# A change to a kernel

A Trainium2 kernel in raw Bass. Each change is traced through the code before it is run; then its result is given, and at the end why.

## The inputs

From the reference program:

~~~python
D_MODEL = 1024
BATCH = 1
SEQ = 128
DEPTH = 1
DEC_BATCH = 1
DEC_SEQ = 512
PAST_LEN = 128
GRID_W = 64
CONV_WIDTH = D_MODEL // 2
DN_HEADS = 4
DN_DK = (D_MODEL // 2) // DN_HEADS
DN_DV = (D_MODEL // 2) // DN_HEADS
DN_KEY = DN_HEADS * DN_DK
DN_VAL = DN_HEADS * DN_DV
CHUNK = 64
D_FF = 2816
N_MOD = 9
EPS = 1e-6
PROJ_DIM = 3 * CONV_WIDTH + 2 * DN_KEY + 2 * DN_VAL + 4 * DN_HEADS
SPLITS = [CONV_WIDTH, 2 * CONV_WIDTH, 3 * CONV_WIDTH,
          3 * CONV_WIDTH + 2 * DN_KEY + DN_VAL,
          3 * CONV_WIDTH + 2 * DN_KEY + 2 * DN_VAL]
kernel_name = "hybrid_conv_gdn_macaron_diffusion_step"
_drawn_inputs = setup_inputs
def setup_inputs(seed: int = 0) -> dict:
    key = jax.random.key(seed)
    ks = jax.random.split(key, 24)
    nrm = lambda k, shape, s: jax.random.normal(k, shape, jnp.float32) * s
    gain = lambda k, shape: 1.0 + 0.02 * jax.random.normal(k, shape, jnp.float32)
    dt = jnp.exp(jax.random.uniform(ks[15], (DEPTH, 2, DN_HEADS), jnp.float32,
                                    np.log(1e-3), np.log(1e-1)))
    return {
        "x_prompt": nrm(ks[0], (BATCH, SEQ, D_MODEL), 1.0),
        "x_sample": nrm(ks[1], (DEC_BATCH, DEC_SEQ, D_MODEL), 1.0),
        "state_dn_fwd": nrm(ks[2], (DEC_BATCH, DEPTH, DN_HEADS, DN_DK, DN_DV), 1.0),
        "state_dn_bwd": nrm(ks[3], (DEC_BATCH, DEPTH, DN_HEADS, DN_DK, DN_DV), 1.0),
        "c": nrm(ks[4], (DEC_BATCH, D_MODEL), 1.0),
        "c_ctx": nrm(ks[5], (D_MODEL,), 1.0),
        "w_ada": nrm(ks[6], (DEPTH, D_MODEL, N_MOD * D_MODEL), 0.5 * D_MODEL ** -0.5),
        "b_ada": nrm(ks[7], (DEPTH, N_MOD * D_MODEL), 0.02),
        "norm_ffn1": gain(ks[8], (DEPTH, D_MODEL)),
        "w_ffn1_in": nrm(ks[9], (DEPTH, D_MODEL, 2 * D_FF), D_MODEL ** -0.5),
        "w_ffn1_out": nrm(ks[10], (DEPTH, D_FF, D_MODEL), D_FF ** -0.5),
        "norm_mix": gain(ks[11], (DEPTH, D_MODEL)),
        "w_mix_in": nrm(ks[12], (DEPTH, D_MODEL, PROJ_DIM), D_MODEL ** -0.5),
        "conv_w": nrm(ks[13], (DEPTH, 3, CONV_WIDTH), 3 ** -0.5),
        "dn_conv_w": nrm(ks[14], (DEPTH, 3, 2 * DN_KEY + DN_VAL), 3 ** -0.5),
        "dn_a_log": jnp.log(jax.random.uniform(ks[16], (DEPTH, 2, DN_HEADS), jnp.float32, 1.0, 16.0)),
        "dn_dt_bias": dt + jnp.log(-jnp.expm1(-dt)),
        "dn_norm": gain(ks[17], (DEPTH, DN_DV)),
        "w_mix_out": nrm(ks[18], (DEPTH, CONV_WIDTH + DN_VAL, D_MODEL), (CONV_WIDTH + DN_VAL) ** -0.5),
        "norm_ffn2": gain(ks[19], (DEPTH, D_MODEL)),
        "w_ffn2_in": nrm(ks[20], (DEPTH, D_MODEL, 2 * D_FF), D_MODEL ** -0.5),
        "w_ffn2_out": nrm(ks[21], (DEPTH, D_FF, D_MODEL), D_FF ** -0.5),
        "norm_final": gain(ks[22], (D_MODEL,)),
    }
def setup_inputs(seed=0):
    import zlib
    import numpy as np
    out = dict(_drawn_inputs(seed))
    spreads = {}
    factors = {'state_dn_bwd': 2.887,
     'norm_ffn1': 8.0,
     'dn_norm': 64.0,
     'norm_ffn2': 21.738,
     'norm_final': 7.935}
    for name, (base, spread) in spreads.items():
        noise = np.random.default_rng([zlib.crc32(name.encode()), seed]).standard_normal(out[name].shape)
        drawn = base * np.exp(spread * noise) if base else spread * noise
        out[name] = __import__('jax').numpy.asarray(drawn.astype(out[name].dtype))
    for name, factor in factors.items():
        out[name] = (out[name] * factor).astype(out[name].dtype)
    return out
~~~

## The kernel

This version passes the check below. Parts that the changes do not touch are left out, as marked.

~~~python
from contextlib import ExitStack
import numpy as np
import concourse.bass as bass
from concourse import mybir
F32 = mybir.dt.float32
F32R = mybir.dt.float32r
BF16 = mybir.dt.bfloat16
ALU = mybir.AluOpType
ACT = mybir.ActivationFunctionType
P = 128
D = 1024
KD = D // P
TP, TS = 128, 512
T = TP + TS
TH = T // 2
NC = T // P
FF = 2816
KF = FF // P
KO = ((0, 8), (8, 15), (15, 22))
NP = (6, 4)
S0 = (0, KF - NP[0])
SE = (S0[1], S0[1] + KF - NP[1])
# ... lines 23 to 32 left out
GROUPS_DN = 2 * NC
# ... lines 34 to 45 left out
OW = 512
NH = 8
NPL = KF - 2 * NH
OB = ((0, 4, 5, 6, 7), (1, 2, 3, 0, 4))
BX, BY, BZ, BW = (4, 5), (0, 1), (6, 7), (2, 3)
def p_four(k, j):
    return 4 * k + j
def p_left(k, j):
    return 4 * NH + 3 * k + j
def p_right(k, j):
# ... lines 56 to 75 stand in the diff
A_MI = A_F1O + KD
A_MO = A_MI + 28
# ... lines 78 to 110 left out
def hybrid_layer(nc, x_prompt, x_sample, state_f, state_b, c, c_ctx, w_ada, b_ada, norm1, w1i, w1o, norm_mix,
# ... lines 112 to 114 left out
    with ctx:
        sem = lambda name: ctx.enter_context(nc.semaphore(name))
        place = {"at": 16512}
        def sb(name, shape, dt, at=None):
            size = int(np.prod(shape[1:])) * (2 if dt == BF16 else 4)
            if at is None:
                at = place["at"]
                place["at"] += (size + 31) // 32 * 32
            return nc.alloc_sbuf_tensor_at(name, shape, dt, offset=at)
        x = sb("x", [P, KD, T], F32)
        at_h = place["at"]
# ... lines 126 to 155 left out
        KB = 1024
# ... lines 157 to 260 left out
        w3_lo = sb("w3_lo", [P, KD * P], F32R, at=at_h + 4 * (KD + 6) * (T + 2) + 16)
# ... lines 262 to 264 left out
        yc_lo = sb("yc_lo", [P, 4, T], F32R, at=at_g + 24 * B)
# ... lines 266 to 273 stand in the diff
        at_rinv = at_ssq - 2592
        w_raws = [sb(f"w_row{i}", [P, OW], F32, at=at) for i, at in enumerate(
            [at_wraw + 2 * KB * i for i in range(4)] + [at_h + 8 * KB, at_h + 10 * KB, at_rinv, at_rinv + 2 * KB])]
        ring_hi = [sb(f"ring_hi{i}", [P, OW], F32R, at=at_whi + 2 * KB * i) for i in range(4)]
        ring_lo = [sb(f"ring_lo{i}", [P, OW], F32R, at=at_wlo + 2 * KB * i) for i in range(4)]
# ... lines 279 to 281 left out
        xs = sb("xs", [P, NH, OW], F32, at=at_x)
        xs_lo = sb("xs_lo", [P, NH, OW], F32R, at=at_x)
        gp_hi = sb("gp_hi", [P, NPL, T], F32R, at=at_x)
        at_far = at_g + KF * B
        gs_hi = sb("gs_hi", [P, NH, 4, 2 * P], F32R, at=at_far)
        s4_at = (at_x + 16 * KB, at_far + 32 * KB)
# ... lines 288 to 294 stand in the diff
        HW4 = 4 * P
        GB = KF * B
        g32 = sb("g32", [P, KF, T], F32, at=at_g)
# ... lines 298 to 300 left out
        xn = [sb(f"xn{i}", [P, T], F32, at=at_g + (12 + i) * B) for i in range(2)]
# ... lines 302 to 307 stand in the diff
        VB = 4 * 4 * TH
        V = [{n: twin(f"{n}_{f}", [P, 4, TH], at_g + GB + 2 * VB * i, VB) for i, n in enumerate(names)}
             for f, names in enumerate((("T2", "T1", "T3", "T4"), ("T2", "T3", "T1", "T4")))]
        B11, B21, B22 = (twin(n, [P, 4, TH], at_h + 2 * VB * i, VB) for i, n in enumerate(("B11", "B21", "B22")))
        w_more = sb("w_more", [P, 2, KD * P], F32, at=at_h + 6 * VB)
# ... lines 313 to 324 left out
        ps = [ctx.enter_context(nc.psum_tensor(f"ps{i}", [P, 512], F32)) for i in range(8)]
        acc = [[ps[2 * s][:, 0:TH], ps[2 * s + 1][:, 0:TH]] for s in (0, 1, 3)]
        accw = [[ps[2 * s][:, 0:TH], ps[2 * s + 1][:, 0:TH + 2]] for s in (0, 1, 3)]
        PART = (slice(0, TH), slice(TH, T))
        PARTW = (slice(0, TH), slice(TH, T + 2))
# ... lines 330 to 332 left out
        in_id, in_vec = sem("in_id"), sem("in_vec")
# ... lines 334 to 346 left out
        sq_rdy, ssq_rdy, sum_mm, rt_rdy, r_rdy = (sem(n) for n in ("sq_rdy", "ssq_rdy", "sum_mm", "rt_rdy", "r_rdy"))
        hh_rdy, h_rdy, pb_rdy = sem("hh_rdy"), sem("h_rdy"), sem("pb_rdy")
        sa_rdy, gp_rdy, gh_rdy, g_rdy = sem("sa_rdy"), sem("gp_rdy"), sem("gh_rdy"), sem("g_rdy")
        x_upd = sem("x_upd")
        vsum, vhi, vlo = sem("vsum"), sem("vhi"), sem("vlo")
        r_in = [sem("r_in_even"), sem("r_in_odd")]
        sum_rdy, oh_rdy, op_rdy, pr_done = sem("sum_rdy"), sem("oh_rdy"), sem("op_rdy"), sem("pr_done")
# ... lines 354 to 375 left out
        in_sum = sem("in_sum")
        x_mm, xm_rdy, tr_mm, tt_mm, t_rdy, lev_rdy = (sem(n) for n in (
# ... lines 378 to 380 left out
        re_rdy, rc_rdy, eq_rdy, e_rdy, wa_rdy, wc_rdy, ls_rdy = (sem(n) for n in (
            "re_rdy", "rc_rdy", "eq_rdy", "e_rdy", "wa_rdy", "wc_rdy", "ls_rdy"))
        in_sel, st_sel, SEL_ST = pair("in_sel"), sem("st_sel"), 16 * 8
        st_lt, in_lt = sem("st_lt"), sem("in_lt")
# ... lines 385 to 387 left out
        osq_rdy, oq_rdy, osum, ort_rdy, orr_rdy, oz_rdy, ob_mm, on_rdy, yh_rdy, yl_rdy = (sem(n) for n in (
            "osq_rdy", "oq_rdy", "osum", "ort_rdy", "orr_rdy", "oz_rdy", "ob_mm", "on_rdy", "yh_rdy", "yl_rdy"))
        xt_rdy, st_rows, in_rows = (sem(n) for n in ("xt_rdy", "st_rows", "in_rows"))
# ... lines 391 to 401 stand in the diff
        p1_rdy, c11_rdy, as_rdy = ((lambda s, i=i: (act_ev, 3 * s + (i + 1))) for i in range(3))
        g_made = lambda f, i: (gp_rdy, i + (KF * f + 1))
        g_before = lambda f, s: g_made(f, s + (NP[f] - 1 - S0[f]))
# ... lines 405 to 409 left out
        SUMS_AT = tuple((j, b) for j in range(1, 7) for b, m in enumerate((2, 2, 1) if j == 6 else (1, 1 if j in (2, 5) else 2, 2)) for _ in range(m))
# ... lines 411 to 437 stand in the diff
                return QKV0 + P * qkv_tile(n)
# ... lines 439 to 446 left out
        def step(c, d):
# ... lines 448 to 466 left out
        def _(sp):
# ... lines 468 to 494 left out
            w_out_v = [w[0].rearrange("(k p) f -> p k f", p=P) for w in (w1o, w2o)]
# ... lines 496 to 518 left out
            def load_out_columns(u0, src):
                for q in range(3 * KD):
                    k0, k1 = KO[q % 3]
                    load_w(u0 + q, q % 2, src[:, k0:k1, P * (q // 3):P * (q // 3) + P], k1 - k0)
                    if q == 2:
                        sp.wait_ge(op_rdy, 7 * SE[0])
                        sp.wait_ge(pr_done, 7 * SE[0])
                        load_columns(KD)
                        load_columns(KD + 1)
                    for n in range(KD + 2, 5 * KD):
                        if slot_of[n - 2] == divmod(q - 3, 3):
# ... lines 530 to 555 stand in the diff
                        for j in range(2):
                            sp.dma_start(gb[:, j, :], d_gate[j:j + 1, :].to_broadcast([P, D])).then_inc(in_rows, 16)
                    if n >= 12 and n % 2 == 0 and (n - 12) // 2 < NC:
                        t = (n - 12) // 2
                        for b in range(4):
# ... lines 561 to 567 stand in the diff
                sp.wait_ge(xt_rdy, k + 1)
                sp.dma_start(d_xb[k], xb[:, k, :]).then_inc(st_rows, 16)
            def load_pair(f, s, q, cols):
                for b in range(2):
                    dst = raw_of(f, s, q)[:, b, :].rearrange("p (k f) -> p k f", k=KD)
                    sp.dma_start(dst, w_in_v[f][:, :, cols(b)]).then_inc(r_in[q], 16)
            pair_cols = lambda i: lambda b: slice(P * i + b * FF, P * i + b * FF + P)
            def load_pairs(f):
                sp.wait_ge(mm_done, U_OUT[f])
                load_pair(f, S0[f] + 1, 1, pair_cols(NP[f] + 1))
                r0 = S0[f] // 2 + 1
                if f == 1:
                    for k in range(KD):
                        s = 2 * r0 + k
                        sp.wait_ge(op_rdy, 7 * s - 8)
# ... lines 583 to 585 left out
                with sp.Fori(r0, SE[f] // 2) as r:
                    for q in range(2):
                        sp.wait_ge(op_rdy, 14 * r + (7 * q - 8))
                        load_pair(f, None, q, lambda b: bass.ds(2 * P * r + (P * (NP[f] - S0[f] + q) + b * FF), P))
                sp.wait_ge(op_rdy, 7 * (SE[f] - 2) + 6)
# ... lines 591 to 599 left out
            def store_mask(m, d):
                sp.dma_start(d_ex[2 * m + d].rearrange("p (h j) -> p h j", j=P),
                             view(consts[:, C_NEG + d * P:], [[NCONST, P], [0, HEADS], [1, P]])).then_inc(st_rows, 16)
            def load_dt(m, d):
# ... lines 604 to 610 stand in the diff
                    sp.wait_ge(qg_rdy[d], m - 1)
                else:
                    sp.wait_ge(qn_rdy, NC)
                sp.wait_ge(st_rows, 16 * (GROUPS_DN + 2))
# ... lines 615 to 773 left out
        def _(pe):
            def unit(u, slot, kt, hi, lo, a_slot, start=True, stop=True, k0=0, h_wait=None, wide=True,
                     between=lambda k: None):
                to, part = (accw, PARTW) if wide else (acc, PART)
# ... lines 778 to 947 left out
            def seven(f, s, q):
                X, Y, Z, W = xyzw[q]
                T1, T2, T3, T4 = (V[f][n] for n in ("T1", "T2", "T3", "T4"))
                first = isinstance(s, int) and s == S0[f]
                early = isinstance(s, int) and s < S0[f] + 2
                if early:
                    acc_wait(A_OUT[f] // 2 - 2 + (1 if first else 2), 0)
                    pe.wait_ge(*tl_rdy(f, 4 if first else 6))
                else:
                    pe.wait_ge(*c11_rdy(s - 2))
                product(s, 0, X, A11, b11_g if first else B11)
                if not early:
                    pe.wait_ge(*u2_rdy(s - 2))
                product(s, 1, Y, S2, T2)
                if early:
                    acc_wait(A_OUT[f] // 2 - 2 + (1 if first else 2), 1)
                else:
                    pe.wait_ge(*c21_rdy(s - 2))
                product(s, 2, Z, S3, T3)
                if not early:
                    pe.wait_ge(*c12_rdy(s - 2))
                product(s, 3, W, S1, T1)
                pe.wait_ge(*p1_rdy(s))
                if first:
                    pe.wait_ge(*tl_rdy(f, 5))
                product(s, 4, X, A12, B21, again=True)
                pe.wait_ge(*u3_rdy(s))
                product(s, 5, Z, A22, T4, again=True)
                pe.wait_ge(*c22_rdy(s))
                if first:
                    pe.wait_ge(*tl_rdy(f, 6))
                product(s, 6, W, S4, B22, again=True)
# ... lines 980 to 1409 left out
        def _(act):
# ... lines 1411 to 1538 left out
            def seven(f, s, q, prep=True, before_c11=lambda: None):
                X, Y, Z, W = xyzw[q]
                first = isinstance(s, int) and s == S0[f]
                if not first:
                    act.wait_ge(*c12_rdy(s - 1))
                    nc.scalar.activation(c12, c12, ACT.Silu).then_inc(act_ev, 1)
                act.wait_ge(pr_done, 7 * s + 1)
                if not first:
                    act.wait_ge(*u2_rdy(s - 1))
                nc.scalar.activation(p1, X, ACT.Copy).then_inc(act_ev, 1)
                hi_last(f, s, q, ((mm_done, U_OUT[f]),) * 2 if first else ((pr_done, 7 * s - 1), (pr_done, 7 * s)))
                if first:
                    part_hi(f, 5, B21, hf[:, 4:KD, 0:TH])
                    part_hi(f, 6, B22, hf[:, 4:KD, TH:T])
                    for i in range(2):
                        act.wait_ge(*tl_rdy(f, 4))
                        nc.scalar.activation(B11[i][:, :, :], b11_g[i][:, :, :].bitcast(F32), ACT.Copy).then_inc(vhi, 1)
                if prep:
                    hi_a11(f, s + 1, 1 - q, (pr_done, 7 * s + 1))
                before_c11()
                act.wait_ge(pr_done, 7 * s + 5)
                act.wait_ge(*g_before(f, s))
                nc.scalar.activation(c11, X, ACT.Silu).then_inc(act_ev, 1)
                if prep:
                    hi_four(f, s + 1, 1 - q, (pr_done, 7 * s + 5))
            def halve_hi(f, k):
                last = 7 * (SE[f] - 1)
                act.wait_ge(pr_done, last + (6 if k >= 12 else ((2, 4, 3), (2, 3, 4))[f][k // 4]))
                if k >= 20:
                    act.wait_ge(op_rdy, 7 * SE[f])
                act.wait_ge(*g_made(f, k))
                nc.scalar.activation(g2_hi[:, k, :], g32[:, k, :], ACT.Copy).then_inc(gh_rdy, 1)
            def g_hi(i):
# ... lines 1572 to 1578 stand in the diff
                    k = i // 2 - NH
                    act.wait_ge(*mm_of(p_four(k, 3)))
                    if i % 2 == 0:
                        dst, src = gs_hi[:, k, 0:2, :].rearrange("p a t -> p (a t)"), g32[:, NH + k, P:5 * P]
                    else:
                        dst = gs_hi[:, k, 3, :].rearrange("p (a t) -> p a t", a=2)
                        src = g32[:, k:k + NH + 1:NH, 0:P]
                elif i < 4 * NH + NPL:
                    r = i - 4 * NH
                    act.wait_ge(*mm_of(p_four(NH - 1, 3)))
                    act.wait_ge(*g_made(1, 2 * NH + r))
# ... lines 1590 to 1596 stand in the diff
                src, ready = operand(p)
                act.wait_ge(*ready)
                if p > 3:
                    act.wait_ge(*mm_of(p - 4))
                else:
                    act.wait_ge(pr_done, LAST + (1, 1, 6, 6)[p])
                nc.scalar.activation(ring_hi[p % 4][:, :], src[:, :], ACT.Copy).then_inc(fo_hi, 1)
# ... lines 1604 to 1609 left out
            def rows_start_hi():
                for p in (1, 2, 3):
                    out_hi(p)
                act.wait_ge(*c12_rdy(SE[1] - 1))
# ... lines 1614 to 1926 left out
            def row_sum(c, t):
                n = NC * c + t
                act.wait_ge(*out_added(n + c))
                if n > 1:
                    act.wait_ge(sq_rdy, NC + 2 * KD + n - 1)
                nc.scalar.activation((sa, pn)[n % 2][:, 0:OW], yo[:, t, OW * c:OW * c + OW], ACT.Square,
                                     accum_out=rs[:, n:n + 1]).then_inc(sq_rdy, 1)
            def half_sum(i):
                n = 2 * NC - 1 + i
                act.wait_ge(*out_added(n + 1))
                act.wait_ge(sq_rdy, NC + 2 * KD + n - 1)
                at = OW + OW // 2 * i
# ... lines 1939 to 1956 stand in the diff
                p = p_four(k + 1, 0)
# ... lines 1958 to 1965 left out
            for i in range(4):
# ... lines 1967 to 1974 stand in the diff
            for k in range(1, NH):
                out_hi(p_left(k, 0))
                if k < NH - 1:
                    g_hi(2 * NH + 2 * k + 2)
                out_hi(p_left(k, 1))
# ... lines 1980 to 2006 left out
        def _(dve):
# ... lines 2008 to 2033 left out
            def gains(m, k0=0, k1=KD):
                row = (R_N1, R_NM, R_N2)[m]
# ... lines 2036 to 2146 left out
            def seven(f, s, q, prep=True, before_c21=lambda: None):
                X, Y, Z, W = xyzw[q]
                raw = raw_of(f, s, q)
                first = isinstance(s, int) and s == S0[f]
                if not first:
                    dve.wait_ge(pr_done, 7 * s)
                    nc.vector.tensor_tensor(c12, u2, xyzw[1 - q][3], ALU.add).then_inc(dve_ev, 1)
                operand_lo(s, 3, S1, S1[2][:, :])
                operand_lo(s, 4, A12, raw[:, 0, HW4:])
                if not first:
                    gate_pair(f, s - 1)
                dve.wait_ge(pr_done, 7 * s + 2)
                dve.wait_ge(*p1_rdy(s))
                if first:
                    dve.wait_ge(*n_rdy(f, KD - 1))
                else:
                    dve.wait_ge(*c12_rdy(s - 1))
                nc.vector.tensor_tensor(u2, p1, Y, ALU.add).then_inc(dve_ev, 1)
                operand_lo(s, 5, A22, raw[:, 1, HW4:])
                dve.wait_ge(pr_done, 7 * s + 3)
                dve.wait_ge(*u2_rdy(s))
                if not first:
                    dve.wait_ge(*c22_rdy(s - 1))
                nc.vector.tensor_tensor(u3, u2, Z, ALU.add).then_inc(dve_ev, 1)
                if first:
                    part_lo(f, 5, B21, block(1, 0))
                operand_lo(s, 6, S4, S4f[:, :])
                dve.wait_ge(pr_done, 7 * s + 4)
                dve.wait_ge(*u3_rdy(s))
                dve.wait_ge(*g_before(f, s))
                nc.vector.tensor_tensor(c22, u3, W, ALU.add).then_inc(dve_ev, 1)
                if first:
                    part_lo(f, 6, B22, block(1, 1))
                if prep:
                    sums_of(f, s + 1, 1 - q, (pr_done, 7 * s + 4))
                    operand_lo(s + 1, 0, A11, raw_of(f, s + 1, 1 - q)[:, 0, 0:HW4])
                    last_sum(f, s + 1, 1 - q)
                before_c21()
                dve.wait_ge(pr_done, 7 * s + 6)
                nc.vector.tensor_tensor(c21, u2, Z, ALU.add).then_inc(dve_ev, 1)
                if prep:
                    operand_lo(s + 1, 1, S2, S2[2][:, :])
                    operand_lo(s + 1, 2, S3, S3[2][:, :])
# ... lines 2190 to 2193 left out
            def g_lo(i):
                dve.wait_ge(gh_rdy, KF + i + 1)
                if i < 2 * NH:
                    k = i // 2
                    hi = gs_hi[:, k, 2 * (i % 2):2 * (i % 2) + 2, :].rearrange("p a t -> p (a t)")
# ... lines 2199 to 2210 stand in the diff
                        hi = gs_hi[:, k, 3, :].rearrange("p (a t) -> p a t", a=2)
                        dst, src = (g[:, k:k + NH + 1:NH, 0:P] for g in (g2_lo, g32))
                elif i < 4 * NH + NPL:
                    r = i - 4 * NH
                    hi, dst, src = gp_hi[:, r, :], g2_lo[:, 2 * NH + r, :], g32[:, 2 * NH + r, :]
                else:
                    b = i - 4 * NH - NPL
                    hi, dst, src = gs_hi[:, 4 * b:4 * b + 4, 2, :], s4_lo[b][:, :, :], s4[b][:, :, :]
                nc.vector.tensor_tensor(dst, src, hi.bitcast(F32), ALU.subtract).then_inc(g_rdy, 1)
            def out_lo(p):
                dve.wait_ge(fo_hi, FO_HI + p + 1)
                if p < 4:
# ... lines 2223 to 2228 stand in the diff
                out_lo(0)
# ... lines 2230 to 2235 stand in the diff
                out_lo(3)
                g_lo(3)
                gate_pair(1, SE[1] - 1)
            def strassen(f):
                T1, T2, T3, T4 = (V[f][n] for n in ("T1", "T2", "T3", "T4"))
                n, u, raw = 2 * NP[f], U_IN[f], w_first[f]
                t_sum(f, 0, T1, block(0, 1), block(0, 0))
                t_sum(f, 1, T3, block(1, 1), block(0, 1))
# ... lines 2244 to 2271 left out
                r0 = S0[f] // 2
                if f == 1:
                    dve.wait_ge(*th_rdy(f, 8))
                    for k in range(KD):
# ... lines 2276 to 2289 stand in the diff
                    return
                def out_early():
                    halve_lo(f, 0)
                    halve_lo(f, 1)
                    dve.wait_ge(pr_done, 7 * SE[f] - 2)
# ... lines 2295 to 2298 left out
                dve.wait_ge(pr_done, 7 * SE[f])
# ... lines 2300 to 2471 left out
            def sub_start(b):
# ... lines 2473 to 2476 left out
                xs = x_of[b]
# ... lines 2478 to 2482 left out
            def sub_rows(j1, j0, b=0):
                neg, xs, tmp = sub["n"], x_of[b], sub["tmp"]
# ... lines 2485 to 2789 left out
            def residual_rows(c, t):
                last = t == NC - 1
                n = NC * c + (0 if c == 1 and last else t + c)
                cols = slice(OW * c, OW * c + OW)
                if last:
# ... lines 2795 to 2806 stand in the diff
                dve.wait_ge(oc_done, 2 * NC - 1 + i)
                nc.vector.tensor_tensor(moved[i][:, 0:OW // 2], ps[6 + i][:, 0:OW // 2], gb[:, 1, at], ALU.mult
                                        ).then_inc(x_upd, 1)
                dve.wait_ge(*out_read(n))
                nc.vector.tensor_tensor(yo[:, NC - 1, at], yo[:, NC - 1, at], moved[i][:, 0:OW // 2], ALU.add
                                        ).then_inc(x_upd, 1)
# ... lines 2813 to 2815 left out
            def second_half(t):
                dve.wait_ge(*inverted(t))
                nc.vector.scalar_tensor_tensor(out=yo[:, t, OW:], in0=yo[:, t, OW:], scalar=rfin[:, t:t + 1],
                                               in1=nf_b[:, OW:], op0=ALU.mult, op1=ALU.mult).then_inc(r_rdy, 1)
            def combine(out, a, one, two, op, step, *ready):
                dve.wait_ge(*ready)
# ... lines 2822 to 2847 left out
            for k in range(1, NH):
# ... lines 2849 to 2855 left out
                out_lo(p_left(k, 2))
            for r in range(NPL):
                g_lo(4 * NH + r)
                out_lo(p_plain(0, r))
# ... lines 2860 to 2874 stand in the diff
            for t in range(NC - 1):
# ... lines 2876 to 2882 left out
            dve.wait_ge(sq_rdy, NC + 2 * KD + 2 * NC)
            nc.vector.scalar_tensor_tensor(out=rb[:, NC - 1:], in0=rs[:, 2 * NC - 1:2 * NC], scalar=1.0 / D,
                                           in1=rb[:, NC - 1:], op0=ALU.mult, op1=ALU.add).then_inc(yn_rdy, 1)
# ... lines 2886 to 2889 left out
        def _(pool):
# ... lines 2891 to 2893 left out
            def decayed_qk(n, d):
# ... lines 2895 to 2900 left out
                nc.gpsimd.tensor_tensor(kep[d][:, :, :], qkv[:, 4:8, c0 * P:c0 * P + P], Erow[d][:, :, :], ALU.mult
# ... lines 2902 to 2911 stand in the diff
                if g == GROUPS_DN - 1:
                    nc.gpsimd.memset(u_of[2][:, :, :], 0.0)
                decayed_qk(*divmod(g, 2))
# ... lines 2915 to 2920 left out
            def mask(n, m):
# ... lines 2922 to 2924 left out
                if i > 1:
                    pool.wait_ge(x_mm, i - 1)
                nc.gpsimd.tensor_tensor(NT[i % 2][:, :, :], LT[:, :, :], rep(lev[:, m, :]), ALU.mult).then_inc(lev_rdy, 1)
# ... lines 2928 to 2939 left out
            for n in range(NC):
# ... lines 2941 to 2963 left out
                if n > 0:
                    pool.wait_ge(tr_mm, 3 * n - 1)
                    pool.wait_ge(e_rdy, 2 * n)
                expand(Rc[0], n, 3).then_inc(lev_rdy, 1)
# ... lines 2968 to 2973 left out
            pool.wait_ge(e_rdy, 2 * NC)
            for k in range(4):
                pool.wait_ge(yh_rdy, k + 1)
                nc.gpsimd.tensor_tensor(yc_lo[:, k, :], yc[:, k, :], yc_hi[:, k, :].bitcast(F32), ALU.subtract
                                        ).then_inc(yl_rdy, 1)
            for i in range(EARLY):
# ... lines 2980 to 3058 stand in the diff
_OUTS = [(1, TP, D), (1, TS, D), (1, 1, HEADS, P, P), (1, 1, HEADS, P, P)]
# ... lines 3060 to 3075 left out
~~~

## The check

Each version is built for the chip and then run in the instruction-level simulator with its race detector on. The run must end, and the outputs must be finite and agree with the reference within bounds. A version can fail by a data race, a semaphore race, a deadlock, NaN or inf, wrong values, a read of memory that it has not written, or a refusal by the build. The simulator fills memory that was never written with NaN and refuses most reads of bytes that still belong to an earlier tile.

## Change 1, to the kernel above

~~~diff
--- before.py
+++ after.py
@@ -56,20 +56,18 @@
     return 7 * NH + NPL + 2 * k + j
 def p_plain(c, r):
     return (7 + 2 * c) * NH + NPL * c + r
-def w_block(n):
-    if n < 3 * NH:
-        k, j = divmod(n, 3)
-        return ((k, 1), (NH + k, 1), (k, 0))[j]
-    n -= 3 * NH
-    c, n = divmod(n, 2 * NH + NPL)
-    return (n // 2 + NH * (n % 2) if n < 2 * NH else n, c)
-def r_left(k, j):
-    return 3 * NH + 2 * k + j
-def r_right(k, j):
-    return 5 * NH + NPL + 2 * k + j
-def r_plain(c, r):
-    return (5 + 2 * c) * NH + NPL * c + r
-R_ALL = 7 * NH + 2 * NPL
+def w_block(p):
+    if p < 4 * NH:
+        k, j = divmod(p, 4)
+        return ((k, 0, None), (k, 0, 1), (k, 0, 0), (k, 0, 2))[j]
+    if p < 7 * NH:
+        k, j = divmod(p - 4 * NH, 3)
+        return ((k, 0, None), (NH + k, 0, None), (k, 0, 3))[j]
+    if p < p_right(0, 0):
+        return p - 5 * NH, 0, None
+    n = p - p_right(0, 0)
+    return (n // 2 + NH * (n % 2) if n < 2 * NH else n), 1, None
+R_ALL = 9 * NH + 2 * NPL
 U_IN, U_OUT = (U_F1I, U_F2I), (U_F1O, U_F2O)
 A_F1I = 0
 A_F1O = A_F1I + 2 * NP[0]
@@ -266,8 +264,6 @@
         yo_lo = sb("yo_lo", [P, 4, T], F32R, at=at_g + 28 * B)
         U1 = [sb(f"U1{a}", [P, OW], F32, at=at_h + 2 * KB * a) for a in range(2)]
         U3 = [sb(f"U3{a}", [P, OW], F32, at=at_h + 4 * KB + 2 * KB * a) for a in range(2)]
-        T3b = [sb(f"T3b{i}", [P, OW], F32, at=at_h + 2 * KB * i) for i in range(2)]
-        T1b = [sb(f"T1b{i}", [P, OW], F32, at=at_h + 4 * KB + 2 * KB * i) for i in range(2)]
         yo = sb("yo", [P, NC, D], F32, at=at_h + 12 * KB)
         gb = sb("gb", [P, 2, D], F32, at=at_h + 32 * KB)
         assert 40 * KB <= 2 * 4 * KD * (T + 2)
@@ -288,7 +284,6 @@
         s4 = [sb(f"s4_{i}", [P, 4, 2 * P], F32, at=at) for i, at in enumerate(s4_at)]
         s4_lo = [sb(f"s4_lo{i}", [P, 4, 2 * P], F32R, at=at) for i, at in enumerate(s4_at)]
         t2_at = lambda k: at_far + KF * B - 2 * KB * (k + 1)
-        T2s = [sb(f"T2s{k}", [P, OW], F32, at=t2_at(k)) for k in range(NH)]
         moved = [sb(f"moved{i}", [P, OW], F32, at=t2_at(i)) for i in range(2)]
         nf_b = sb("nf_b", [P, D], F32, at=t2_at(7))
         assert s4_at[1] + 4 * KB <= t2_at(7) and 4 * NPL * T <= 16 * KB
@@ -302,6 +297,7 @@
         xb = sb("xb", [P, KD, T], F32, at=at_g + 14 * B)
         d_xb = nc.dram_tensor("d_xb", [KD, P, T], F32).ap()
         d_gate = nc.dram_tensor("d_gate", [2, D], F32).ap()
+        d_ws = nc.dram_tensor("d_ws", [4, NH, P, OW], F32).ap()
         def twin(name, shape, at, size):
             return (sb(name + "_hi", shape, F32R, at=at), sb(name + "_lo", shape, F32R, at=at + size),
                     sb(name + "_sum", shape, F32, at=at + size))
@@ -391,11 +387,11 @@
         oc_done, yn_rdy, y_lo, out_done = (sem(n) for n in ("oc_done", "yn_rdy", "y_lo", "out_done"))
         out_read, out_added = ((lambda n, i=i: (x_upd, 2 * KD + 2 * n + i + 1)) for i in range(2))
         fr_in, FR_IN = in_ke + in_qk + in_sel + [in_lt, st_lt], (64, 64, 144, 144, 96, 64, 80, 80)
-        (fo_mm, FO_MM), (fo_hi, FO_HI), (fo_rdy, FO_RDY), (pt_rdy, PT) = (
-            (x_mm, 15), (xm_rdy, 15), (t_rdy, 10), (lev_rdy, 35))
-        (fp_rdy, FP), (fe_rdy, FE), (pf_rdy, PF), (ps_rdy, PS), (yg_rdy, YG) = (
-            (re_rdy, 10), (rc_rdy, 10), (eq_rdy, 10), (e_rdy, 10), (wa_rdy, 10))
-        nf_in = sem("nf_in")
+        (fo_mm, FO_MM), (fo_hi, FO_HI), (fo_rdy, FO_RDY) = (x_mm, 15), (xm_rdy, 15), (t_rdy, 10)
+        (fp_rdy, FP), (fe_rdy, FE), (pf_rdy, PF), (ps_rdy, PS) = (
+            (re_rdy, 10), (rc_rdy, 10), (eq_rdy, 10), (e_rdy, 10))
+        ws_in, WS_IN = (in_sum, sem("ws_in")), 16 * 4 * NH
+        nf_in, NF_IN = in_id, 16
         inverted, second_done = ((lambda t, i=i: (r_rdy, 6 + 2 * t + i + 1)) for i in range(2))
         GROUPS = ((0, 0, TP), (1, TP, T))
         u2_rdy, u3_rdy, c22_rdy, c21_rdy, c12_rdy = ((lambda s, i=i: (dve_ev, 5 * s + (i + 1))) for i in range(5))
@@ -411,27 +407,12 @@
         slot_of = {n: SUMS_AT[7 * (n // KD - 1) + max(n % KD - 1, 0) - (1 if n % KD == 0 and n > KD else 0)]
                    for n in range(KD, 5 * KD)}
         raw_in = lambda n: (fr_in[n % 8], FR_IN[n % 8] + 16 * (n // 8) + 16)
-        t3_rdy, t2_rdy, t1_rdy = ((lambda k, i=i: (pt_rdy, PT + 3 * k + i + 1)) for i in range(3))
-        t4_rdy = lambda k: (pt_rdy, PT + 3 * NH + k + 1)
         lo_of, mm_of = (lambda p: (fo_rdy, FO_RDY + p + 1)), (lambda p: (fo_mm, FO_MM + p + 1))
         rows_of = lambda i: (g_rdy, KF + i + 1)
-        s_made = lambda i: (ps_rdy, PS + i + 1)
+        s_made = lambda k: (ps_rdy, PS + (4 * (k // 2) + 3 if k < 4 else 8 + 3 * (k // 2 - 2) + 3))
         LAST = 7 * (SE[1] - 1)
         def operand(p):
-            if p < 4 * NH:
-                k, j = divmod(p, 4)
-                return ((w_raws[(3 * k + 2) % 8], raw_in(3 * k + 2)), (T2s[k], t2_rdy(k)), (T3b[k % 2], t3_rdy(k)),
-                        (T1b[k % 2], t1_rdy(k)))[j]
-            if p < 7 * NH:
-                k, j = divmod(p - 4 * NH, 3)
-                if j == 2:
-                    return T2s[k], t4_rdy(k)
-                n = r_left(k, j)
-            elif p < p_right(0, 0):
-                n = r_plain(0, p - p_plain(0, 0))
-            else:
-                n = r_right(0, 0) + p - p_right(0, 0)
-            return w_raws[n % 8], raw_in(n)
+            return w_raws[p % 8], raw_in(p)
         PIECES = ((0, 0, TP, 0, 0), (0, TP, TH, 1, TP), (1, 0, TH, 1, TH))
         def strip_col(n):
             if n < CONV0:
@@ -530,26 +511,18 @@
                             load_columns(n)
             def load_out_rows():
                 sp.wait_ge(st_rows, 16 * (GROUPS_DN + 2 + KD + 2))
+                for i in range(2):
+                    sp.wait_ge(ws_in[i], WS_IN)
                 for n in range(R_ALL):
                     if n == 4:
                         sp.wait_ge(pr_done, LAST + 5)
                     if n == 6:
                         sp.wait_ge(*c12_rdy(SE[1] - 1))
-                    m = n - 8
-                    if 0 <= m < 3 * NH:
-                        k, j = divmod(m, 3)
-                        sp.wait_ge(*(t1_rdy, t3_rdy, t1_rdy)[j](k))
-                        if j == 2:
-                            sp.wait_ge(*lo_of(p_four(k, 0)))
-                    elif 3 * NH <= m < r_plain(0, 0):
-                        k, j = divmod(m - 3 * NH, 2)
-                        sp.wait_ge(*lo_of(p_left(k, j)))
-                        if j == 1:
-                            sp.wait_ge(*t4_rdy(k))
-                    elif m >= r_plain(0, 0):
-                        sp.wait_ge(*lo_of(m - r_plain(0, 0) + p_plain(0, 0)))
-                    row, c = w_block(n)
-                    sp.dma_start(w_raws[n % 8][:, :], w_out_v[1][:, row, OW * c:OW * c + OW]).then_inc(fr_in[n % 8], 16)
+                    if n >= 8:
+                        sp.wait_ge(*lo_of(n - 8))
+                    row, c, made = w_block(n)
+                    src = w_out_v[1][:, row, OW * c:OW * c + OW] if made is None else d_ws[made, row]
+                    sp.dma_start(w_raws[n % 8][:, :], src).then_inc(fr_in[n % 8], 16)
                     if n == 10:
                         sp.wait_ge(pr_done, 7 * SE[1])
                         sp.wait_ge(op_rdy, 7 * SE[1])
@@ -561,7 +534,7 @@
                             sp.dma_start(yo[32 * b:32 * b + 32, t, :].rearrange("p (c j) -> p c j", j=32),
                                          view(d_xb[0, 0, P * t + 32 * b:], [[T, 32], [32 * T, D // 32], [1, 32]])
                                          ).then_inc(in_rows, 16)
-                    if n == r_right(3, 1):
+                    if n == p_right(3, 1):
                         sp.dma_start(nf_b[:, :], norm_f.rearrange("(a f) -> a f", a=1).to_broadcast([P, D])
                                      ).then_inc(nf_in, 16)
             def store_turned(k):
@@ -604,7 +577,7 @@
                 if m > 0:
                     sp.wait_ge(lt_rdy[d], m)
                     sp.wait_ge(qk_rdy[d], m)
-                sp.wait_ge(in_sum, 32 * (m + 1))
+                sp.wait_ge(in_sum, WS_IN + 32 * (m + 1))
                 sp.dma_start(flat_of(DT[d]), d_ex[2 * m + d]).then_inc(in_dt[d], 16)
             def load_erow(m, d):
                 if m > 1:
@@ -1572,7 +1545,7 @@
                 if i < 2 * NH:
                     k = i // 2
                     act.wait_ge(pr_done, LAST + (2, 2, 3, 3, 3, 4, 4, 6)[k])
-                    act.wait_ge(*s_made(3 if k < 4 else 6))
+                    act.wait_ge(*s_made(k))
                     dst = gs_hi[:, k, 2 * (i % 2):2 * (i % 2) + 2, :].rearrange("p a t -> p (a t)")
                     src = g32[:, k, P:5 * P] if i % 2 == 0 else xs[:, k, :]
                 elif i < 4 * NH:
@@ -1590,7 +1563,7 @@
                     dst, src = gp_hi[:, r, :], g32[:, 2 * NH + r, :]
                 else:
                     b = i - 4 * NH - NPL
-                    act.wait_ge(*s_made(7))
+                    act.wait_ge(ps_rdy, PS + (8 if b == 0 else 15))
                     dst, src = gs_hi[:, 4 * b:4 * b + 4, 2, :], s4[b][:, :, :]
                 nc.scalar.activation(dst, src, ACT.Copy).then_inc(gh_rdy, 1)
             def out_hi(p):
@@ -1939,18 +1912,18 @@
                 nc.scalar.activation((sa, pn)[n % 2][:, 0:OW // 2], yo[:, NC - 1, at:at + OW // 2], ACT.Square,
                                      accum_out=rs[:, n:n + 1]).then_inc(sq_rdy, 1)
             def last_root():
-                act.wait_ge(yn_rdy, 2)
+                act.wait_ge(yn_rdy, NC + 2)
                 act.wait_ge(sq_rdy, NC + 2 * KD + 2 * NC + 1)
                 nc.scalar.activation(rfin[:, NC - 1:], rs[:, 2 * NC:], ACT.Sqrt, bias=rb[:, NC - 1:], scale=1.0 / D
                                      ).then_inc(rt_rdy, 1)
             def row_root(t):
-                act.wait_ge(yn_rdy, 1)
+                act.wait_ge(yn_rdy, NC + 1)
                 act.wait_ge(sq_rdy, NC + 2 * KD + NC + t + 1)
                 nc.scalar.activation(rfin[:, t:t + 1], rs[:, NC + t:NC + t + 1], ACT.Sqrt, bias=rb[:, t:t + 1],
                                      scale=1.0 / D).then_inc(rt_rdy, 1)
             def first_half(t):
                 act.wait_ge(*inverted(t))
-                act.wait_ge(yg_rdy, YG + t + 1)
+                act.wait_ge(yn_rdy, t + 1)
                 nc.scalar.activation(yo[:, t, 0:OW], yo[:, t, 0:OW], ACT.Copy, scale=rfin[:, t:t + 1]).then_inc(y_lo, 1)
             nc.scalar.activation(rfin[:, 0:1], eps[:, :], ACT.Sqrt)
             for k in range(NH - 1):
@@ -1967,8 +1940,6 @@
                 g_hi(2 * NH + i)
             for a in range(2):
                 act.wait_ge(*mm_of(p_four(NH - 1, 0)))
-                act.wait_ge(*lo_of(p_four(NH - 1, 2)))
-                act.wait_ge(*t2_rdy(NH - 1))
                 nc.scalar.activation(U1[a][:, :], ps[BX[a]][:, :], ACT.Copy).then_inc(fp_rdy, 1)
             for j in range(3):
                 out_hi(p_left(0, j))
@@ -2199,12 +2170,11 @@
                     if i % 2 == 0:
                         dst, src = g2_lo[:, k, P:5 * P], g32[:, k, P:5 * P]
                     else:
-                        dve.wait_ge(*s_made(3 if k < 4 else 7))
+                        dve.wait_ge(ps_rdy, PS + 15)
                         dst, src = xs_lo[:, k, :], xs[:, k, :]
                 elif i < 4 * NH:
                     k = i // 2 - NH
                     if i % 2 == 0:
-                        dve.wait_ge(*s_made(7))
                         hi = gs_hi[:, k, 0:2, :].rearrange("p a t -> p (a t)")
                         dst, src = g2_lo[:, NH + k, P:5 * P], g32[:, NH + k, P:5 * P]
                     else:
@@ -2223,6 +2193,25 @@
                     dve.wait_ge(pr_done, LAST + (5, 5, 7, 7)[p])
                 nc.vector.tensor_tensor(ring_lo[p % 4][:, :], operand(p)[0][:, :], ring_hi[p % 4][:, :].bitcast(F32),
                                         ALU.subtract).then_inc(fo_rdy, 1)
+            def s_sums(i):
+                step, part = divmod(i, 2)
+                top, low = slice(2 * step, 2 * step + 2), slice(NH + 2 * step, NH + 2 * step + 2)
+                a11, a21, a22 = g32[:, top, P:3 * P], g32[:, top, 3 * P:5 * P], g32[:, low, 3 * P:5 * P]
+                s1, s2 = xs[:, top, 0:2 * P], xs[:, top, 2 * P:4 * P]
+                made = PS + (4 * step if step < 2 else 8 + 3 * (step - 2))
+                if part == 0:
+                    dve.wait_ge(*g_made(1, NH + 2 * step + 1))
+                    nc.vector.tensor_tensor(s1, a21, a22, ALU.subtract).then_inc(ps_rdy, 1)
+                    dve.wait_ge(ps_rdy, made + 1)
+                    nc.vector.tensor_tensor(s2, s1, a11, ALU.subtract).then_inc(ps_rdy, 1)
+                else:
+                    nc.vector.tensor_tensor(a21, a11, a21, ALU.subtract).then_inc(ps_rdy, 1)
+                    if step < 2:
+                        dve.wait_ge(ps_rdy, made + 2)
+                        nc.vector.tensor_tensor(s4[0][:, top, :], g32[:, low, P:3 * P], s2, ALU.add).then_inc(ps_rdy, 1)
+            def s_last():
+                nc.vector.tensor_tensor(s4[1][:, :, :], g32[:, NH + 4:NH + 8, P:3 * P], xs[:, 4:8, 2 * P:4 * P], ALU.add
+                                        ).then_inc(ps_rdy, 1)
             def rows_early_lo():
                 g_lo(0)
                 g_lo(1)
@@ -2230,6 +2219,7 @@
                 g_lo(2)
             def rows_start_lo():
                 out_lo(1)
+                s_last()
                 dve.wait_ge(pr_done, 7 * SE[1])
                 nc.vector.tensor_tensor(c12, u2, xyzw[1][3], ALU.add).then_inc(dve_ev, 1)
                 out_lo(2)
@@ -2276,14 +2266,16 @@
                         s = S0[f] + 1 + k
                         seven(f, s, s % 2, before_c21=lambda: turn_blocks(k))
                     r0 += KD // 2
-                    with dve.Fori(r0, r0 + 1) as r:
+                if f == 1:
+                    for i in range(8):
+                        s = 2 * r0 + 1 + i
+                        if i == 2:
+                            dve.wait_ge(st_rows, 16 * (GROUPS_DN + 2 + KD + 2))
+                        seven(f, s, s % 2, before_c21=lambda: s_sums(i))
+                else:
+                    with dve.Fori(r0, SE[f] // 2 - 1) as r:
                         for q in (1, 0):
                             seven(f, 2 * r + (2 - q), q)
-                    r0 += 1
-                    dve.wait_ge(st_rows, 16 * (GROUPS_DN + 2 + KD + 2))
-                with dve.Fori(r0, SE[f] // 2 - 1) as r:
-                    for q in (1, 0):
-                        seven(f, 2 * r + (2 - q), q)
                 if f == 1:
                     seven(f, SE[f] - 1, 1, prep=False, before_c21=rows_early_lo)
                     rows_start_lo()
@@ -2795,12 +2787,25 @@
                     dve.wait_ge(*mm_of(p_plain(c, 1 if c else NPL - 1)))
                 else:
                     dve.wait_ge(oc_done, (NC - 1) * c + t + 1)
-                nc.vector.tensor_tensor(moved[n % 2][:, :], ps[OB[c][t]][:, :], gb[:, min(t, 1), cols], ALU.mult
-                                        ).then_inc(x_upd, 1)
+                m, source = moved[n % 2][:, :], ps[OB[c][t]][:, :]
+                if (t > 2) if c == 0 else (t == 1 or t == 2):
+                    nc.vector.tensor_tensor(m, source, U1[(t - 1) % 2][:, :], ALU.subtract if c else ALU.add
+                                            ).then_inc(pf_rdy, 1)
+                    dve.wait_ge(pf_rdy, PF + (t - 2 if c == 0 else t + 6))
+                    source = m
+                nc.vector.tensor_tensor(m, source, gb[:, min(t, 1), cols], ALU.mult).then_inc(x_upd, 1)
                 dve.wait_ge(*out_read(n))
-                if (c, t) in ((0, 3), (1, NC - 1)):
-                    dve.wait_ge(pf_rdy, PF + (12 if c else 8))
-                nc.vector.tensor_tensor(yo[:, t, cols], yo[:, t, cols], moved[n % 2][:, :], ALU.add).then_inc(x_upd, 1)
+                if c == 1 and t > 2:
+                    dve.wait_ge(pf_rdy, PF + 2 * (t - 3) + 4)
+                nc.vector.tensor_tensor(yo[:, t, cols], yo[:, t, cols], m, ALU.add).then_inc(x_upd, 1)
+            def fold(a):
+                nc.vector.tensor_tensor(U3[a][:, :], U3[a][:, :], gb[:, 1, OW:], ALU.mult).then_inc(pf_rdy, 1)
+                dve.wait_ge(pf_rdy, PF + 2 * a + 3)
+                nc.vector.tensor_tensor(yo[:, 3 + a, OW:], yo[:, 3 + a, OW:], U3[a][:, :], ALU.add).then_inc(pf_rdy, 1)
+            def gained_half(t):
+                dve.wait_ge(nf_in, NF_IN + 16)
+                dve.wait_ge(sq_rdy, NC + 2 * KD + t + 1)
+                nc.vector.tensor_tensor(yo[:, t, 0:OW], yo[:, t, 0:OW], nf_b[:, 0:OW], ALU.mult).then_inc(yn_rdy, 1)
             def residual_half(i):
                 n = 2 * NC + i
                 at = slice(OW + OW // 2 * i, OW + OW // 2 * (i + 1))
@@ -2860,15 +2865,20 @@
             for b in range(2):
                 out_lo(p_right(0, b))
                 g_lo(4 * NH + NPL + b)
-            dve.wait_ge(in_rows, 16 * (T // 32 + 2))
             for k in range(1, NH):
                 for j in range(2):
                     out_lo(p_right(k, j))
+                if k == 1:
+                    dve.wait_ge(in_rows, 16 * (T // 32 + 2))
                 if k > 1 and k - 2 < NC:
                     residual_rows(0, k - 2)
             for r in range(NPL):
                 out_lo(p_plain(1, r))
-                if r == 3:
+                if 0 < r < 3:
+                    fold(r - 1)
+                if 0 < r < NC + 1:
+                    gained_half(r - 1)
+                if r == NPL - 1:
                     dve.wait_ge(sq_rdy, NC + 2 * KD + NC)
                     nc.vector.tensor_scalar(rb[:, :], rs[:, 0:NC], 1.0 / D, EPS, ALU.mult, ALU.add).then_inc(yn_rdy, 1)
             residual_rows(1, NC - 1)
@@ -2902,10 +2912,39 @@
                                         ).then_inc(qg_rdy[d], 1)
             def add_row(m, d):
                 pool.dma_start(d_ex[2 * m + d], gc_rows(m, d), accum_op=ALU.add).then_inc(in_sum, 16)
+            w_out_p = w2o[0].rearrange("(k p) f -> p k f", p=P)
+            def weight_sums(i):
+                ks = (2 * i, 2 * i + 1)
+                ready, n = ws_in[i % 2], 16 * 16 * (i // 2)
+                def added(j, k, row, c):
+                    pool.dma_start(d_ws[j, k], w_out_p[:, row, OW * c:OW * c + OW], accum_op=ALU.add).then_inc(ready, 16)
+                for k in ks:
+                    for j in (0, 2):
+                        pool.dma_start(d_ws[j, k], w_out_p[:, k, OW:D]).then_inc(ready, 16)
+                pool.wait_ge(ready, n + 16 * 4)
+                for k in ks:
+                    added(0, k, NH + k, 1)
+                    added(2, k, k, 0)
+                pool.wait_ge(ready, n + 16 * 8)
+                for k in ks:
+                    pool.dma_start(d_ws[1, k], d_ws[0, k]).then_inc(ready, 16)
+                pool.wait_ge(ready, n + 16 * 10)
+                for k in ks:
+                    added(1, k, k, 0)
+                pool.wait_ge(ready, n + 16 * 12)
+                for k in ks:
+                    pool.dma_start(d_ws[3, k], d_ws[1, k]).then_inc(ready, 16)
+                pool.wait_ge(ready, n + 16 * 14)
+                for k in ks:
+                    added(3, k, NH + k, 0)
+                pool.wait_ge(ready, n + 16 * 16)
+            for i in range(NH // 2):
+                pool.wait_ge(pr_done, 7 * (4 * i) + 7)
+                weight_sums(i)
             pool.wait_ge(st_rows, 16 * (GROUPS_DN + 2))
             for m in range(NC):
                 if m > 0:
-                    pool.wait_ge(in_sum, 32 * m)
+                    pool.wait_ge(in_sum, WS_IN + 32 * m)
                 for d in range(2):
                     add_row(m, d)
             for g in range(2, GROUPS_DN):
@@ -2980,79 +3019,6 @@
                 oc = ot[:, :, ODONE[i] * P:ODONE[i] * P + P]
                 pool.wait_ge(osq_rdy, i + 1)
                 nc.gpsimd.tensor_tensor(oc, oc, zs[:, :, ODONE[i] * P:ODONE[i] * P + P], ALU.mult).then_inc(oz_rdy, 1)
-            def s_sums(b):
-                top, low = slice(4 * b, 4 * b + 4), slice(NH + 4 * b, NH + 4 * b + 4)
-                a11, a21, a22 = g32[:, top, P:3 * P], g32[:, top, 3 * P:5 * P], g32[:, low, 3 * P:5 * P]
-                s1, s2 = xs[:, top, 0:2 * P], xs[:, top, 2 * P:4 * P]
-                pool.wait_ge(*g_made(1, NH + 4 * b + 3))
-                nc.gpsimd.tensor_tensor(s1, a21, a22, ALU.subtract).then_inc(ps_rdy, 1)
-                pool.wait_ge(*s_made(4 * b))
-                nc.gpsimd.tensor_tensor(s2, s1, a11, ALU.subtract).then_inc(ps_rdy, 1)
-                nc.gpsimd.tensor_tensor(a21, a11, a21, ALU.subtract).then_inc(ps_rdy, 1)
-            def s_last(b):
-                top, low = slice(4 * b, 4 * b + 4), slice(NH + 4 * b, NH + 4 * b + 4)
-                pool.wait_ge(*s_made(4 * b + 1))
-                nc.gpsimd.tensor_tensor(s4[b][:, :, :], g32[:, low, P:3 * P], xs[:, top, 2 * P:4 * P], ALU.add
-                                        ).then_inc(ps_rdy, 1)
-            pool.wait_ge(xt_rdy, KD)
-            s_sums(0)
-            s_last(0)
-            s_sums(1)
-            def w_sums(k):
-                b12, b22, b11 = (w_raws[(3 * k + j) % 8] for j in range(3))
-                pool.wait_ge(*raw_in(3 * k))
-                pool.wait_ge(*raw_in(3 * k + 1))
-                if k > 1:
-                    pool.wait_ge(*lo_of(p_four(k - 2, 2)))
-                else:
-                    pool.wait_ge(pr_done, LAST + 1)
-                nc.gpsimd.tensor_tensor(T3b[k % 2][:, :], b12[:, :], b22[:, :], ALU.add).then_inc(pt_rdy, 1)
-                pool.wait_ge(*raw_in(3 * k + 2))
-                pool.wait_ge(op_rdy, 7 * SE[1])
-                pool.wait_ge(pr_done, LAST + (6 if k == NH - 1 else 4))
-                pool.wait_ge(*t3_rdy(k))
-                nc.gpsimd.tensor_tensor(T2s[k][:, :], T3b[k % 2][:, :], b11[:, :], ALU.add).then_inc(pt_rdy, 1)
-                if k > 1:
-                    pool.wait_ge(*lo_of(p_four(k - 2, 3)))
-                nc.gpsimd.tensor_tensor(T1b[k % 2][:, :], b11[:, :], b12[:, :], ALU.add).then_inc(pt_rdy, 1)
-            for k in range(NH):
-                w_sums(k)
-                if k == 1:
-                    pool.wait_ge(pr_done, LAST + 6)
-                    s_last(1)
-            def w_last(k):
-                pool.wait_ge(*raw_in(r_left(k, 1)))
-                pool.wait_ge(*lo_of(p_four(k, 1)))
-                nc.gpsimd.tensor_tensor(T2s[k][:, :], T2s[k][:, :], w_raws[r_left(k, 1) % 8][:, :], ALU.add
-                                        ).then_inc(pt_rdy, 1)
-            def fold(i):
-                step, a, added = i // 4, i // 2 % 2, i % 2
-                t = (3, 3, 1)[step] + a
-                cols = slice(0, OW) if step == 1 else slice(OW, D)
-                if i == 0:
-                    pool.wait_ge(fe_rdy, FE + 6)
-                    pool.wait_ge(in_rows, 16 * (T // 32 + 2))
-                if added:
-                    pool.wait_ge(pf_rdy, PF + i)
-                    nc.gpsimd.tensor_tensor(yo[:, t, cols], yo[:, t, cols], (U1 if step == 2 else U3)[a][:, :],
-                                            ALU.subtract if step == 2 else ALU.add).then_inc(pf_rdy, 1)
-                else:
-                    if step == 1:
-                        pool.wait_ge(pf_rdy, PF + 2 * a + 2)
-                    nc.gpsimd.tensor_tensor((U1 if step == 2 else U3)[a][:, :], (U1 if step else U3)[a][:, :],
-                                            gb[:, 1, cols], ALU.mult).then_inc(pf_rdy, 1)
-            for k in range(3):
-                w_last(k)
-            for k in range(3, NH):
-                fold(k - 3)
-                w_last(k)
-            for i in range(NH - 3, 12):
-                fold(i)
-            for t in range(NC):
-                if t == 0:
-                    pool.wait_ge(nf_in, 16)
-                pool.wait_ge(sq_rdy, NC + 2 * KD + t + 1)
-                nc.gpsimd.tensor_tensor(yo[:, t, 0:OW], yo[:, t, 0:OW], nf_b[:, 0:OW], ALU.mult).then_inc(yg_rdy, 1)
 _INS = ["x_prompt", "x_sample", "state_dn_fwd", "state_dn_bwd", "c", "c_ctx", "w_ada", "b_ada", "norm_ffn1",
         "w_ffn1_in", "w_ffn1_out", "norm_mix", "w_mix_in", "conv_w", "dn_conv_w", "dn_a_log", "dn_dt_bias", "dn_norm",
         "w_mix_out", "norm_ffn2", "w_ffn2_in", "w_ffn2_out", "norm_final"]
~~~

### Trace

**Step 1. Hunks in order.**
- `w_block(p)` is now indexed by product, giving row, column half and `made`. `R_ALL` becomes 84.
- `T3b`, `T1b` and `T2s` are dropped, and DRAM `d_ws` `[4, NH, P, OW]` is added.
- Semaphores: `pt_rdy` and `yg_rdy` go. `ws_in = (in_sum, new)`, `WS_IN = 512`, and `nf_in` becomes `in_id` with base 16. `s_made(k)` is redefined over `ps_rdy` (`e_rdy`, base 10).
- `operand(p)` is always `w_raws[p % 8]`.
- SP `load_out_rows` and `load_dt` get new waits.
- ACT `g_hi`, `last_root`, `row_root`, `first_half` and the U1 copies get changed waits.
- DVE `g_lo` gets changed waits. `s_sums`, `s_last`, `fold` and `gained_half` are added. The second FFN's loop is unrolled.
- Pool gains `weight_sums` and loses its old tail.

**Step 2. Does `w_block` give the same operands?** For j = 0..3 of `p_four` the old operands were b11, T2, T3, T1. The new ones are `(k,0,None)`, `d_ws[1]`, `d_ws[0]`, `d_ws[2]`. In `weight_sums`, `d_ws[0]` = b12 + b22 (`added(0, k, NH + k, 1)`), `d_ws[2]` = b12 + b11, `d_ws[1]` = copy of `d_ws[0]` + b11, and `d_ws[3]` = `d_ws[1]` + b21. These are T3, T1, T2, T4. For p = 56, p - 40 = 16 = 2·NH. For p = 62, n = 0 gives row 0, c = 1. For p = 83, n = 21. All indices agree.

**Step 3. Are the accumulating DMAs ordered?** One call issues 4 + 4 + 2 + 2 + 2 + 2 = 16 DMAs, adding 256. The waits at 4, 8, 10, 12, 14 and 16 times 16 each equal everything issued so far on that semaphore. The Trainium skill's DMA page says only the full count means landed, and that an accumulate must wait for the earlier DMA on its bytes; both hold. Two calls per semaphore reach 512 = `WS_IN`. The later `in_sum` waits are shifted by 512. SP waits for both semaphores before reading `d_ws`.

**Step 4. Can Pool stall in the first FFN?** Its waits on `pr_done` are 7, 35, 63 and 91. `SE[0]` = 16, so the first FFN reaches 112. They are met.

**Step 5. Ring reuse.** Load n ≥ 8 waits `lo_of(n - 8)`. `out_lo` itself waits for `fo_hi`, so both readers of the slot are finished. Loads 0 to 7 keep their guards at n = 4 and n = 6. This holds.

**Step 6. Unrolled sevens.** `S0[1]` = 16 and `SE[1]` = 34. The KD loop runs s = 17..24, then r0 = 12. The new loop runs s = 25..32, with q = s % 2, so q = 1 at 25, as the old loop had. The `st_rows` wait comes at i = 2, s = 27, where `gate_pair(1, 26)` makes g index 14, the first block sharing bytes with `xb`. The same point was guarded before.

**Step 7. `s_sums`, with counts relative to PS.**
- i = 0: waits g index 9. Index 12 is already made at s = 25. Adds 2.
- i = 1: a21 in place, then s4, reaching 4.
- i = 2, 3: reach 8.
- i = 4, 5 (step 2, no s4): reach 11.
- i = 6, 7: reach 14. The last trip waits for g index 15, and index 18 exists by s = 31.

`s_made(k)` gives 3, 3, 7, 7, 11, 11, 14, 14, matching the a21 writes. After the eight trips the counter stands at PS + 14. The only fifteenth increment is in `s_last`.

**Step 8. Where does `s_last` stand, and is T4 still read under it?** It stands in `rows_start_lo`, after `out_lo(1)`. `s4[1]` occupies `at_far` + 32768..36864. V's T4 begins at 30720, so they share bytes. Product 5 reads T4. `seven(f, 33, 1, prep=False, ...)` waits `pr_done` ≥ 7·33 + 6 before c21, ahead of `rows_start_lo`. That closes the overlap.

**Step 9. Who waits for PS + 15 before `s_last`?** ACT's second s4 copy waits `PS + 15` from another queue, and late, which is harmless. In DVE's `g_lo`, the odd branch for i < 16 now has `dve.wait_ge(ps_rdy, PS + 15)`. Its callers in DVE order are:
- `seven(f, SE[f] - 1, 1, prep=False, before_c21=rows_early_lo)` calls `rows_early_lo` inside product group 33;
- `rows_early_lo` runs `g_lo(0)`, then `g_lo(1)`, `out_lo(0)`, `g_lo(2)`;
- `rows_start_lo` comes after `seven` returns and runs `out_lo(1)`, then `s_last()`.

For `g_lo(1)`, i = 1 < 16 and i % 2 = 1, so the wait asks for PS + 15 = 25. The semaphore stands at 24. The sole instruction that can raise it is `s_last`'s, later on the same DVE queue.

**Step 10. Could anything else raise `ps_rdy`?** It is `e_rdy`. Pool waits `e_rdy` at 2·NC = 10, and PS = 10 is the base from which the passing kernel counted its eight sums exactly. The old wait for k < 4 was `s_made(3)` = PS + 4, which Pool supplied. Pool's `s_sums` and `s_last`, the other incrementers, are deleted. No printed line adds another increment. DVE therefore never passes `g_lo(1)`.

**Step 11. Consequence.** DVE never issues c21 of group 33, `out_lo(0)` or anything later. PE and ACT then wait for `lo_of` and `dve_ev`, and SP for `lo_of(0)` at n = 8. The outputs cannot be completed. ACT's `g_hi(1)` needs only PS + 3, so the gh wait ahead of the fatal one is satisfiable and does not alter the result.

**Step 12. Remaining places.** `pf_rdy` runs 1, 2 for (0,3) and (0,4), 3..6 for the two folds, and 7, 8 for (1,1) and (1,2), matching `t - 2`, `2 * a + 3` and `t + 6`. The U1 signs match the old fold. `yn_rdy` takes NC from `gained_half`, then NC + 1, then NC + 2, consistent with the roots. The nf wait of 32 relies on `in_id` ending at 16, whose increments are left out. U1 at `at_h` no longer shares bytes with T3b and T1b, so its dropped waits are not missed.

**Step 13. Weighing.** The weight sums, the ring and the late arithmetic hold in the printed lines. The wait in `g_lo(1)` precedes, on its own queue, the only increment that can satisfy it, on every schedule. The forecast is a hang in the last product group of the second FFN.

Verdict before the run: it deadlocks (chance of passing: 3 in 100).

### Result

The version deadlocked.

~~~text
DeadlockException: Deadlock detected!
simulate(): machine quiescent with 9 timeline(s) still parked — deadlock:
  Core 0: DVE waits for an instruction of its own.
  The program has branches, so an instruction said to be still to come may never run.
  Core 0: DVE is stuck at I-12752 (TensorTensor, kernel.py:2189): e_rdy (Sem202) is 24 and must be >= 25. DVE I-12763 (TensorTensor, kernel.py:2213) would add 1, but comes 7 instructions after this wait, on the same engine.
  Core 0: PL is stuck at I-13422 (EventSemaphore, just after kernel.py:3021): barrier_Pool_Activation_PE_DVE_SP_gather (Sem96) is 0 and must be >= 4. SP I-13419 (Drain, just after kernel.py:744) would add 1, but comes 113 instructions after I-1018, where SP is stuck; 3 more instructions would add to it.
  Core 0: ACT is stuck at I-9557 (Activation, kernel.py:1587): dve_ev (Sem156) is 168 and must be >= 170. DVE I-12759 (TensorTensor, kernel.py:2157) would add 1, but comes 4 instructions after I-12752, where DVE is stuck; 1 more instruction would add to it.
  Core 0: PE is stuck at I-7379 (EventSemaphore, just before kernel.py:1288): t_rdy (Sem197) is 10 and must be >= 11. DVE I-12755 (TensorTensor, kernel.py:2194) would add 1, but comes 2 instructions after I-12752, where DVE is stuck; 83 more instructions would add to it.
  Core 0: S
~~~

## Trying a fix

Step 9 found this fault: DVE I-12752 is `g_lo(1)`, with `e_rdy` at 24, PS + 14, against 25; I-12763 is `s_last`. For k < 4 the wait must cover only `s4[0]`'s read, PS + 8. Advancing `s_last` would hit T4 under product 5. The message is cut.

~~~diff
--- before.py
+++ after.py
@@ -2171,5 +2171,5 @@
                         dst, src = g2_lo[:, k, P:5 * P], g32[:, k, P:5 * P]
                     else:
-                        dve.wait_ge(ps_rdy, PS + 15)
+                        dve.wait_ge(ps_rdy, PS + (8 if k < 4 else 15))
                         dst, src = xs_lo[:, k, :], xs[:, k, :]
                 elif i < 4 * NH:
~~~

At `g_lo(1)` the counter is 24 and the wait asks for 18, so DVE goes on to c21 and `s_last`. Rows 0 to 3 of `xs` are read by `s4[0]`, complete at PS + 8; rows 4 to 7 still wait for `s_last`, which precedes `g_lo(3)`. The risk is a second fault in the late folds, the `in_id` base or the left-out order of ACT's row sums, none of which this run reached. Chance of passing: 76 in 100.

The patched version passed the check.

The pass confirms that PS + 8 lets DVE reach `s_last`, and that the late folds, the `in_id` count and the row sums, whose order rested on left-out lines, bring no further fault in the simulator; the patched version was not run on a chip. The patch cures the fault and gives up nothing of the change. "must cover only `s4[0]`'s read, PS + 8" is exact for k = 2 and 3; for k = 0 and 1 that read ends at PS + 4.

## Why change 1 failed

The deciding rule is in the code and the message: a wait cannot be met by a later instruction of its own queue. The Trainium skill's PSUM page calls the VectorE queue strict FIFO, so a chip would hang too. Before the change Pool, a separate queue, made all eight sums that `s_made` counted, and for k < 4 DVE asked for `s_made(3)`, which did not depend on anything that DVE issued later.

The trace in hindsight. Step 9 decided it, on the arithmetic of step 7.

Step 11 is false in "SP for `lo_of(0)` at n = 8". At n = 6 SP already waits `c12_rdy(SE[1] - 1)`, which is `dve_ev` 5·33 + 5 = 170. The message has it at 168, and that increment lies behind the stuck wait.

Step 7 is loose in "The last trip waits for g index 15": that wait is in part 0, so trip i = 6 makes it, at s = 31, and the last trip, i = 7, makes no such wait.

Step 12 is false about `T1b` in "no longer shares bytes with T3b and T1b". `U1` occupied `at_h` to + 4 KB, of the two only the bytes of `T3b`; `T1b` coincided with `U3`.

The base of `in_id` in step 12 rested on left-out lines. The patched version keeps those lines, so its pass settles that doubt for the simulator.

To carry over. When work moves from one engine's queue to the queue that waits on its semaphore, list waits and increments in that queue's issue order, including calls made through hooks such as `before_c21`, and check that each threshold is reached by increments already issued there, or made elsewhere without waiting for anything that this queue issues later.
